# A change to a kernel

A Trainium2 kernel in raw Bass. Each change is traced through the code before it is run; then its result is given, and at the end why.

## The inputs

From the reference program:

~~~python
D_MODEL = 1024
BATCH = 1
SEQ = 128
DEPTH = 2
DEC_BATCH = 1
DEC_SEQ = 512
PAST_LEN = 128
GRID_W = 64
N_HEADS = 8
HEAD_K = 128
HEAD_V = 128
HK = N_HEADS * HEAD_K
HV = N_HEADS * HEAD_V
QKV_W = 2 * HK + HV
N_PROJ = QKV_W + HV + 4 * N_HEADS
CONV_K = 5
CHUNK = 64
POOL_WINDOWS = (2, 4, 8, 16)
N_POOL_GROUPS = 4
GC = D_MODEL // N_POOL_GROUPS
D_FF = 2816
N_EXPERTS = 8
TOP_K = 2
D_FF_E = 1408
N_DN = (DEPTH + 1) // 2
N_POOL = DEPTH // 2
N_DENSE = (DEPTH + 1) // 2
N_MOE = DEPTH // 2
ALPHA = (2.0 * DEPTH) ** 0.25
BETA_INIT = (8.0 * DEPTH) ** -0.25
EPS = 1e-6
kernel_name = 'hybrid_deltanet_pool_dit_step'
_drawn_inputs = setup_inputs
def setup_inputs(seed: int = 0) -> dict:
    key = jax.random.key(seed)
    ks = jax.random.split(key, 32)
    f32 = jnp.float32
    def nrm(k, shape, s):
        return jax.random.normal(k, shape, f32) * s
    dt = jnp.exp(jax.random.uniform(ks[12], (N_DN, 2, N_HEADS), f32, math.log(1e-3), math.log(1e-1)))
    return {
        'x_prompt': nrm(ks[0], (BATCH, SEQ, D_MODEL), 1.0),
        'x_sample': nrm(ks[1], (DEC_BATCH, DEC_SEQ, D_MODEL), 1.0),
        'state_dn': nrm(ks[2], (DEC_BATCH, N_DN, 2, N_HEADS, HEAD_K, HEAD_V), 0.1),
        'c': nrm(ks[3], (DEC_BATCH, D_MODEL), 1.0),
        'c_ctx': nrm(ks[4], (D_MODEL,), 1.0),
        'ada_w': nrm(ks[5], (DEPTH, D_MODEL, 6 * D_MODEL), 0.5 * D_MODEL ** -0.5),
        'ada_b': nrm(ks[6], (DEPTH, 6 * D_MODEL), 0.02),
        'ln_g': 1.0 + nrm(ks[7], (DEPTH, 2, D_MODEL), 0.02),
        'ln_b': nrm(ks[8], (DEPTH, 2, D_MODEL), 0.02),
        'dn_w_in': nrm(ks[9], (N_DN, D_MODEL, N_PROJ), D_MODEL ** -0.5),
        'dn_conv': nrm(ks[10], (N_DN, CONV_K, QKV_W), CONV_K ** -0.5),
        'dn_a_log': jnp.log(jax.random.uniform(ks[11], (N_DN, 2, N_HEADS), f32, 1.0, 16.0)),
        'dn_dt_bias': dt + jnp.log(-jnp.expm1(-dt)),
        'dn_norm_g': 1.0 + nrm(ks[13], (N_DN, HEAD_V), 0.02),
        'dn_w_out': nrm(ks[14], (N_DN, HV, D_MODEL), HV ** -0.5 * BETA_INIT),
        'pool_w': nrm(ks[15], (N_POOL, N_POOL_GROUPS, GC, GC), GC ** -0.5 * BETA_INIT),
        'pool_b': nrm(ks[16], (N_POOL, D_MODEL), 0.02),
        'pool_scale': 1.0 + nrm(ks[17], (N_POOL, D_MODEL), 0.02),
        'ffn_w_gu': nrm(ks[18], (N_DENSE, D_MODEL, 2 * D_FF), D_MODEL ** -0.5),
        'ffn_w_down': nrm(ks[19], (N_DENSE, D_FF, D_MODEL), D_FF ** -0.5 * BETA_INIT),
        'moe_router': nrm(ks[20], (N_MOE, D_MODEL, N_EXPERTS), D_MODEL ** -0.5),
        'moe_w_gu': nrm(ks[21], (N_MOE, N_EXPERTS, D_MODEL, 2 * D_FF_E), D_MODEL ** -0.5),
        'moe_w_down': nrm(ks[22], (N_MOE, N_EXPERTS, D_FF_E, D_MODEL), D_FF_E ** -0.5 * BETA_INIT),
    }
def setup_inputs(seed=0):
    import zlib
    import numpy as np
    out = dict(_drawn_inputs(seed))
    spreads = {}
    factors = {'state_dn': 8.0, 'dn_norm_g': 8.0, 'pool_b': 8.0, 'pool_scale': 8.0}
    for name, (base, spread) in spreads.items():
        noise = np.random.default_rng([zlib.crc32(name.encode()), seed]).standard_normal(out[name].shape)
        drawn = base * np.exp(spread * noise) if base else spread * noise
        out[name] = __import__('jax').numpy.asarray(drawn.astype(out[name].dtype))
    for name, factor in factors.items():
        out[name] = (out[name] * factor).astype(out[name].dtype)
    return out
~~~

## The kernel

This version passes the check below. Parts that the changes do not touch are left out, as marked.

~~~python
from contextlib import ExitStack
import numpy as np
import concourse.bass as bass
from concourse import mybir
F32 = mybir.dt.float32
F32R = mybir.dt.float32r
I32 = mybir.dt.int32
U32 = mybir.dt.uint32
ALU = mybir.AluOpType
ACT = mybir.ActivationFunctionType
AX = mybir.AxisListType
P = 128
# ... lines 13 to 16 left out
H = 8
# ... lines 18 to 30 left out
CHUNKS = 4
# ... lines 32 to 93 left out
def backbone(nc, A, out_prompt, out_sample, out_state, mod_dram, xs_dram, ys_dram, xpark, combo_dram):
    with ExitStack() as ctx:
# ... lines 96 to 137 left out
        before = sb("before", [P, 3, T, 12])
# ... lines 139 to 275 left out
        names = """consts_in x_in small_in once_ps cond_ready ada_ps ada_sb bias_in mod_out mod_zero
            slot_free modcol_ready xt_ps xt_ready xh_ready xl_ready z_ready gate_step gate_act q_k_v_ps conv_in conv_step
            silu_done tok_ps sq_done v_ready ss_ps chunk_high chunk_low_dve chunk_low_pool wm_step ss_done rn_step qkn head_ps qkT_ready
# ... lines 279 to 286 left out
        S = {n: sem(n) for n in names}
# ... lines 288 to 298 left out
        ring_of[0].base = 8 + CHUNKS * H + OUT_SLOTS
# ... lines 300 to 342 left out
        def _(sp):
# ... lines 344 to 382 left out
            def chunk_fill(q):
                hd, c = q // CHUNKS, ORDER[q % CHUNKS]
# ... lines 385 to 398 left out
            out_ring.base = KD + CHUNKS * H
# ... lines 400 to 411 left out
            for q in range(RING, 2 + CHUNKS):
                chunk_fill(q)
            for hd in range(H):
                for b, ahead in enumerate((2, 3, None, 4, 5)):
                    i = 2 * (BURSTS * hd + b) + RING
                    ada_loads(i, min(i + 2, 2 * BURSTS * H))
                    q = CHUNKS * (hd + 1) + (ahead or 0)
                    if ahead and q < CHUNKS * H:
                        chunk_fill(q)
                    elif ahead and q < CHUNKS * H + RING:
                        k = q - CHUNKS * H
                        sp.wait_ge(S["slot_free"], 2 * (KD + CHUNKS * H + k + 1))
# ... lines 424 to 434 left out
            sp.wait_ge(S["slot_free"], 2 * RING + 2 * (KD + CHUNKS * H) + 4)
# ... lines 436 to 438 left out
            ring.base += CHUNKS * H + OUT_SLOTS
# ... lines 440 to 548 left out
        def _(pe):
# ... lines 550 to 565 left out
                        mm = pe.transpose(PP[t % 4][:, k * P:(k + 1) * P], x[:, t, k * P:(k + 1) * P], ident)
                    mm.then_inc(S["xt_ps"], 1)
            pe.wait_ge(S["x_in"], 32)
            transpose_x(0, 3)
            pe.wait_ge(S["cond_ready"], 1)
            for k in range(KD):
                s = slot(k)
                for j in range(4):
                    mm = pe.matmul(bank(6)[32 * j:32 * j + 32, :], cs[:, k, :], wring[:, s, j, :],
                                   start=(k == 0), stop=(k == KD - 1))
                mm.then_inc(S["slot_free" if k < KD - 1 else "ada_ps"], 2 if k < KD - 1 else 1)
            pe.wait_ge(S["ada_ps"], 1)
            pe.sem_inc(S["slot_free"], 2)
            ring.base += KD
            pe.wait_ge(S["mod_zero"], 1)
            pe.wait_ge(S["ada_sb"], 1)
            for c in range(4):
                mm = pe.transpose(bank(7)[:, c * P:(c + 1) * P], mod_acc(0)[:, c * P:(c + 1) * P], ident)
            mm.then_inc(S["once_ps"], 1)
            pe.wait_ge(S["modcol_ready"], 1)
            transpose_x(3, T)
            pe.wait_ge(S["consts_in"], 32)
            pe.wait_ge(S["small_in"], 16 * 8)
            for t in range(T):
                pe.wait_ge(S["xt_ready"], max(t + 1, 2))
                pe.wait_ge(S["xt_upper"], max(t + 1, 2))
                for k in range(KD):
                    mm = pe.matmul(bank(2)[:, 32 * t:32 * t + 32], xT[:, k, t * P:(t + 1) * P], wab[:, k, :],
                                   start=(k == 0), stop=(k == KD - 1))
            mm.then_inc(S["once_ps"], 2)
            def tiles(j):
                return slice(j * P, (j + 1) * P)
            def blk(t):
                return slice(HB * t, HB * t + HB)
            def mm5(dst, lhs, rhs, sig):
                for t in range(T):
                    mm = pe.matmul(dst[:, tiles(t)], lhs(t), rhs(t), start=True, stop=True)
                mm.then_inc(S[sig], 1)
            def project(h, lo, hi):
                for i in range(lo, hi):
                    pos, k = i // UNITS, i % UNITS
                    b0, b1 = proj_banks(h, pos)
                    q = CHUNKS * h + pos
                    if k == 0:
                        if pos == 0:
                            pe.wait_ge(S["chunk_low_pool"], h + 1)
                        else:
                            pe.wait_ge(S["chunk_low_dve"], 3 * h + pos)
                        if pos == 0 and h:
                            pe.wait_ge(S["ex_ready"], 2 * h)
                            pe.wait_ge(S["v_ready"], h)
                        elif pos:
                            pe.wait_ge(S["conv_in"], 3 * h + pos)
                    hi, lo = chunk_hi(q)[:, k, :], chunk_of(wring_lo, q)[:, k, :]
                    for n, (w, xs) in enumerate(((hi, xh), (hi, xl), (lo, xh))):
                        for side, b in enumerate((b0, b1)):
                            mm = pe.matmul(bank(b)[:, 0:HALF], w, xs[:, k, HALF * side:HALF * (side + 1)],
                                           start=(k == 0 and n == 0), stop=(k == KD - 1 and n == 2))
                            if k == 0 and (pos or h == 1) and n == 0 and side == 0:
                                mm.then_inc(S["slot_free"], 2)
                    if k == KD - 1:
                        mm.then_inc(S["q_k_v_ps"], 1)
            def mod_burst(b):
                k, out = b % KD, bank(1 + 2 * (b % 2))
                for i in (2 * b, 2 * b + 1):
                    pe.wait_ge(ada_in[i % RING], 16 * (i // RING + 1))
                if b >= 2:
                    pe.wait_ge(S["ada_sb"], b)
                if b % BURSTS < 2 and b >= BURSTS:
                    pe.wait_ge(S["z_ready"], 2 * (b // BURSTS) + 2)
                if b % BURSTS == 2 and b > BURSTS:
                    pe.wait_ge(S["oT_ready"], b // BURSTS + 1)
                for j in range(4):
                    mm = pe.matmul(out[32 * j:32 * j + 32, :], cs[:, k, :], ada_buf(2 * b + j // 2)[:, j % 2, :],
                                   start=True, stop=True)
# ... lines 641 to 646 stand in the diff
            def k_tokens(h):
                pe.wait_ge(S["silu_done"], 3 * h + 1)
                pe.wait_ge(S["conv_in"], 3 * h + 3)
                for t in range(T):
                    mm = pe.transpose(PP[2][:, tiles(t)], cv[:, 2, tok(t):tok(t) + P], ident)
                    if t == 0 and h:
                        mm.then_inc(S["slot_free"], 2)
                mm.then_inc(S["tok_ps"], 1)
            def k_columns(h):
                pe.wait_ge(S["qkn"], h + 1)
                pe.wait_ge(S["ex_ready"], 2 * h + 1)
                for t in range(T):
                    mm = pe.transpose(PP[3][:, tiles(t)], kn[:, tiles(t)], ident)
                mm.then_inc(S["head_ps"], 1)
            def gram_k(h):
                pe.wait_ge(S["qkT_ready"], h + 1)
                pe.wait_ge(S["ex_ready"], 2 * h + 2)
                mm5(PP[2], lambda t: kT_of(h)[:, tiles(t)], lambda t: kT_of(h)[:, tiles(t)], "gram_ps")
            def gram_q(h):
                pe.wait_ge(S["silu_done"], 3 * h + 2)
                mm5(PP[3], lambda t: kT_of(h)[:, tiles(t)], lambda t: q_tile(h, t), "gram_ps")
            def decay(h, i):
                if h == 0 and i == 0:
                    pe.wait_ge(S["mask_ready"], 2)
                    pe.wait_ge(S["gate_act"], 6)
                pe.wait_ge(S["gm_ready"], 4 * h + 2 * i + 2)
                if i:
                    pe.wait_ge(S["qkn"], h + 1)
                for part in (slice(0, 3 * P), slice(3 * P, NT)):
                    out = PP[3 - i][:, part] if part.start == 0 else PP[3 - i][:, 512:512 + NT - 3 * P]
                    pe.matmul(out, strict_mask[:, i, :], span_high[:, i, part], start=True, stop=False)
                    mm = pe.matmul(out, strict_mask[:, i, :], span_low[:, i, part], start=False, stop=True)
                mm.then_inc(S["decay_ps"], 1)
            def v_tokens(h):
                pe.wait_ge(S["silu_done"], 3 * h + 3)
                pe.wait_ge(S["gram_sb"], 2 * h + 1)
                for t in range(T):
                    mm = pe.transpose(PP[2][:, tiles(t)], cv[:, 3, tok(t):tok(t) + P], ident)
                mm.then_inc(S["tok_ps"], 1)
            def side(d, b):
                return halves(1 - b if d else b)
            def vt_level(h, lv):
                n = 2 * lv
                if n < 12:
                    pe.wait_ge(S["off_ready"], h * 12 + n + 2)
                if lv == 0:
                    if h:
                        pe.wait_ge(S["o_upd"], 18 * h)
                else:
                    pe.wait_ge(S["inv_upd"], h * 24 + upd_count(n - 1))
                for t in range(T):
                    for b in range(2):
                        for d in range(2):
                            if n < 12:
                                p = side(d, b)
                                q = halves(b) if lv else p
                                rhs = invT[p, d, blk(t)] if lv else cmd[p, IDC - N_CONST, 0:HB]
                                lhs = offd[p, d, blk(t)]
                            elif b == 0:
                                p, q = halves(1 - d), halves(d)
                                lhs, rhs = across[p, blk(t)], invT[p, d, blk(t)]
                            else:
                                continue
                            mm = pe.matmul(PP[d][q, blk(t)], lhs, rhs, start=True, stop=True)
                            if t == T - 1 and (b == 1 or n == 12):
                                mm.then_inc(S["vt_ps"], 1)
            def xy_level(h, lv):
                n = 2 * lv
                if lv == 1:
                    pe.wait_ge(S["inv_init"], h + 1)
                    pe.wait_ge(S["inv_swapped"], h + 1)
                    pe.wait_ge(S["gram_sb"], 2 * h + 2)
                    pe.wait_ge(S["v_ready"], h + 1)
                    pe.wait_ge(S["ss_done"], 2 * h + 2)
                pe.wait_ge(S["vt_sb"], h * 12 + n)
# ... lines 722 to 753 left out
            out_ring.base = KD + CHUNKS * H
# ... lines 755 to 760 left out
            def out_early(lo, hi):
                for i in range(lo, hi):
                    t, h = i // 6, i % 6
                    if i == 0:
                        pe.wait_ge(S["gram_sb"], 2 * H)
                        pe.wait_ge(S["v_ready"], H)
# ... lines 767 to 826 left out
            def solve(h, k):
                for d in range(2):
                    t = tile_of(k, d)
                    if k == 0:
                        pe.wait_ge(S["v_ready"], h + 1)
# ... lines 832 to 851 left out
            def z_side(h, side, lo, hi):
                if h == H:
                    return
                q = CHUNKS * h + 3
# ... lines 856 to 866 left out
            def scan(h):
# ... lines 868 to 907 left out
                if nx:
                    v_tokens(h + 1)
# ... lines 910 to 935 left out
            v_tokens(0)
# ... lines 937 to 949 left out
            ring.base += CHUNKS * H + OUT_SLOTS
# ... lines 951 to 1181 left out
        def _(pool):
# ... lines 1183 to 1242 left out
            def chunk_low(q):
                pool.wait_ge(S["chunk_high"], q + 1)
# ... lines 1245 to 1250 left out
            chunk_low(CHUNKS)
            for h in range(H):
# ... lines 1253 to 1273 left out
                if h + 2 < H:
                    chunk_low(CHUNKS * (h + 2))
            def row_load(dst, src, signal):
                pool.dma_start(dst, src.partition_broadcast(P)).then_inc(S[signal], 16)
            pool.wait_ge(S["q_k_v_ps"], CHUNKS * H)
# ... lines 1279 to 1347 left out
        def _(act):
# ... lines 1349 to 1376 left out
            def chunk_high(q):
                s, n = (KD + q) % RING, (KD + q) // RING + 1
                for half in slot_loaded[s]:
                    act.wait_ge(half, 32 * n)
                if q >= 2:
                    act.wait_ge(S["slot_free"], 2 * RING + 2 * (KD + q - 1))
                act.activation(chunk_hi(q)[:, :, :], chunk_of(wring, q), ACT.Copy).then_inc(S["chunk_high"], 1)
# ... lines 1384 to 1394 left out
            chunk_high(0)
            chunk_high(1)
# ... lines 1397 to 1407 left out
            def conv_input(h, pos):
                act.wait_ge(S["q_k_v_ps"], CHUNKS * h + pos + 1)
                if h:
                    act.wait_ge(S["conv_step"], 15 * (h - 1) + 5 * (pos + 1))
                else:
                    act.wait_ge(S["pool_const"], 2)
                c = ORDER[pos]
                b0, b1 = PROJ
                act.activation(cbuf[:, c, 2:130], bank(b0)[:, 0:P], ACT.Copy)
                act.activation(cbuf[:, c, 134:6 + HALF], bank(b0)[:, P:HALF], ACT.Copy)
                act.activation(cbuf[:, c, 6 + HALF:6 + NT], bank(b1)[:, 0:HALF], ACT.Copy).then_inc(S["conv_in"], 1)
            def z_silu(h, side):
                if h == 0 or side:
                    act.wait_ge(S["q_k_v_ps"], CHUNKS * h + 4)
                else:
                    act.wait_ge(S["z_side"], h)
                if h >= 5 and side == 0:
                    act.wait_ge(S["mod_out"], 32 * (4 if h == 7 else 3))
                src = bank(3) if h else bank(side)
                act.activation(oT[:, h, HALF * side:HALF * (side + 1)], src[:, 0:HALF], ACT.Silu).then_inc(S["z_ready"], 1)
            def conv_silu(h, pos):
                act.wait_ge(S["conv_step"], 15 * h + 5 * (pos + 1))
                a = cv_of(ORDER[pos], h)
                act.activation(a, a, ACT.Silu).then_inc(S["silu_done"], 1)
            def k_squares(h):
                act.wait_ge(S["tok_ps"], 2 * h + 1)
                if h:
                    act.wait_ge(S["ss_ps"], h)
                act.activation(sq[:, 0:NT], PP[2][:, 0:NT], ACT.Square).then_inc(S["sq_done"], 1)
            def q_squares(h):
                act.wait_ge(S["silu_done"], 3 * h + 2)
                act.wait_ge(S["ss_done"], 2 * h + 1)
                act.activation(sq, cv_of(0, h), ACT.Square).then_inc(S["sq_done"], 1)
            def k_columns(h):
                act.wait_ge(S["head_ps"], h + 1)
                act.activation(kT_of(h), PP[3][:, 0:NT], ACT.Copy).then_inc(S["qkT_ready"], 1)
            def grams(h, i):
                act.wait_ge(S["gram_ps"], 2 * h + i + 1)
                if h:
                    if i:
                        act.wait_ge(S["w_step"], 2 * h)
                    else:
                        act.wait_ge(S["a_step"], 2 * h)
                act.activation(qk if i else kk, PP[2 + i][:, 0:NT], ACT.Copy).then_inc(S["gram_sb"], 1)
            def decays(h, i):
                act.wait_ge(S["decay_ps"], 2 * h + i + 1)
                if h and i == 0:
                    act.wait_ge(S["wm_step"], 2 * h)
                d = 1 - i
                for t in range(T):
                    at = t * P if t < 3 else 512 + (t - 3) * P
                    ins = act.activation(ex[:, i, t * P:(t + 1) * P], PP[3 - i][:, at:at + P], ACT.Exp,
                                         bias=gates5[:, LB, t, h + 8 * d:h + 8 * d + 1])
                ins.then_inc(S["ex_ready"], 1)
            def v_tokens(h):
                act.wait_ge(S["tok_ps"], 2 * h + 2)
                act.activation(v_of(h), PP[2][:, 0:NT], ACT.Copy).then_inc(S["v_ready"], 1)
            def vt_copy(h, n):
                d = n % 2
                act.wait_ge(S["vt_ps"], h * 14 + (n + 1))
                rows_of = slice(0, P) if n < 12 else halves(d)
                act.activation(vt[rows_of, d, :], PP[d][rows_of, 0:NC], ACT.Copy).then_inc(S["vt_sb"], 1)
            def out_square(h):
                act.wait_ge(S["o_upd"], 18 * (h + 1))
                if h:
                    act.wait_ge(S["sso_done"], 2 * (h - 1) + 1)
                act.activation(sqo, oacc, ACT.Square).then_inc(S["sqo_done"], 1)
            def inversion(h):
                nx = h + 1 < H
                if h:
                    act.wait_ge(S["s_read_ps"], 8 * h)
                    act.wait_ge(S["s_upd"], 6 * h)
                for d in range(2):
                    act.dma_start(state[:, d, :], A["state_dn"][0, 0, d, h]).then_inc(S["state_in"], 16)
                if not nx:
                    act.wait_ge(S["combo_step"], 3)
                    act.dma_start(combo_dram[15:19, :].rearrange("r (p i) -> p r i", p=P), ln0_combo[:, :, :]).then_inc(S["ln0_in"], 16)
                vt_copy(h, 2)
                vt_copy(h, 3)
                if nx:
                    conv_input(h + 1, 0)
                vt_copy(h, 4)
                vt_copy(h, 5)
                vt_copy(h, 6)
                vt_copy(h, 7)
                if nx:
                    chunk_high(CHUNKS * (h + 1) + 2)
                vt_copy(h, 8)
                vt_copy(h, 9)
                if nx:
                    conv_input(h + 1, 1)
                vt_copy(h, 10)
                vt_copy(h, 11)
# ... lines 1501 to 1511 stand in the diff
                if h == 5:
                    act.wait_ge(S["mod_out"], 96)
                    for i, c in enumerate((4, 3)):
                        act.dma_start(ln0_raw[:, 2 * i:2 * i + 2, :],
                                      mod_dram[0, :, c * D:(c + 1) * D].rearrange("r (p i) -> p r i", p=P)).then_inc(S["ln0_in"], 16)
                    for i, src in enumerate((A["ln_g"][0, 0], A["ln_b"][0, 0])):
                        act.dma_start(ln0_raw[:, 4 + i, :], src.rearrange("(p i) -> p i", p=P)).then_inc(S["ln0_in"], 16)
            def scan(h):
                nx = h + 1 < H
                def new_values(k):
                    for d in range(2):
                        act.wait_ge(S["solve_ps"], h * 10 + (2 * k + d + 1))
                        if h or k:
                            act.wait_ge(S["s_add_ps"], h * 10 + 2 * (k - 1) + (d + 1))
                        act.activation(vnew[:, d, :], add_bank(d)[:, 2 * P:3 * P], ACT.Copy).then_inc(S["vn_ready"], 1)
# ... lines 1527 to 1532 stand in the diff
                    act.activation(state_new[:, d, :], add_bank(d)[:, 0:P], ACT.Copy).then_inc(S["sp_ready"], 1)
                if nx:
                    decays(h + 1, 0)
                new_values(1)
                for d in range(2):
                    act.wait_ge(S["sp_ready"], h * 2 + (d + 1))
                    act.dma_start(out_state[0, 0, d, h], state_new[:, d, :]).then_inc(S["state_out"], 16)
                if nx:
                    decays(h + 1, 1)
                    k_columns(h + 1)
# ... lines 1543 to 1559 stand in the diff
            conv_input(0, 0)
            chunk_high(2)
            conv_input(0, 1)
            chunk_high(3)
            conv_silu(0, 0)
            conv_input(0, 2)
            act.wait_ge(S["once_ps"], 6)
            cum = bank(6)[:, 0:240].rearrange("p (s q) -> p s q", s=3)
            act.activation(gates5[:, EG:EG + 3, :, :].rearrange("p s t h -> p s (t h)"), cum, ACT.Exp)\
                .then_inc(S["gate_act"], 1)
            k_squares(0)
            conv_silu(0, 1)
            act.wait_ge(S["gate_step"], 11)
            decays(0, 0)
            decays(0, 1)
            k_columns(0)
            grams(0, 0)
            conv_silu(0, 2)
            grams(0, 1)
            z_silu(0, 0)
            z_silu(0, 1)
            v_tokens(0)
            q_squares(0)
            chunk_high(CHUNKS)
            chunk_high(CHUNKS + 1)
            for h in range(H):
                inversion(h)
                scan(h)
            act.wait_ge(S["state_out"], 32 * H + 1)
            def slot_row(tile):
                if isinstance(tile, int):
                    return tile * P
                return tile.with_bounds(min_val=0, max_val=SLOTS - 1) * P
            def ffn(l):
                f = F[l]
                ring_v = ring_of[l]
                def high(k, s, e=0, per=0):
                    nk = half_rows(k, s)
                    w = 256 if k in (10, 11) else 512
                    hs = (2 * k + s) % HALVES
                    act.wait_ge(slot_loaded[ring_v.slot(k)][s], ring_v.loaded(k, e, per))
                    act.activation(whi[:, hs, 0:nk, 0:w], wring[:, ring_v.slot(k), 2 * s:2 * s + nk, 0:w], ACT.Copy)\
                        .then_inc(S["slot_hi"], 1)
                def high_after(m, e, c, n):
                    if m < 24:
                        j, s = m // 4, m % 4
                        if s < 3:
                            act.wait_ge(f["half_done"], c * 28 + n * (3 * j + s + 1))
                        else:
                            act.wait_ge(f["gu_ps"], c * 6 + n * (j + 1))
                    else:
                        a, s = (m - 24) // 6, (m - 24) % 6
                        if s < 5:
                            act.wait_ge(f["half_done"], c * 28 + n * (18 + 5 * a + s + 1))
                        else:
                            act.wait_ge(f["down_ps"], c * 2 + n * (a + 1))
                    k = (m + 4) // 2
                    if k < 18:
                        high(k, m % 2, e, 18)
                    elif l or e == 0:
                        nk, w, hs = 2, 512, (m + 4) % HALVES
                        act.wait_ge(slot_loaded[ring_v.slot(k)][m % 2], ring_v.loaded(k, e, 18))
                        act.activation(whi[:, hs, :, :], wring[:, ring_v.slot(k), 2 * (m % 2):2 * (m % 2) + 2, :], ACT.Copy)\
                            .then_inc(S["slot_hi"], 1)
                def load_tokens(n, c, first=0):
                    with act.Fori(first, n) as t:
                        act.dma_start(xs_stage[:, bass.ds(t, 1), :].rearrange("p a d -> p (a d)"),
                                      xs_dram[bass.ds(slot_row(c + t), P), :])\
                            .then_inc(f["xs_in"], 16)
                def xs_high(i, t, g, b):
                    act.wait_ge(f["xsT_ps"], 2 * (i + t) + (g + 1))
                    act.activation(xTh[:, 4 * g:4 * g + 4, t * P:(t + 1) * P],
                                   bank(b).rearrange("p (k t) -> p k t", k=4), ACT.Copy).then_inc(f["xTh_ready"], 1)
                def h_high(q0, n, j):
                    nk = 2 if j < 5 else 1
# ... lines 1635 to 1769 left out
        def _(dve):
# ... lines 1771 to 1804 left out
            def chunk_low(q):
                dve.wait_ge(S["chunk_high"], q + 1)
# ... lines 1807 to 1835 left out
            def conv(h, pos, lo, hi):
                c = ORDER[pos]
                a = cv_of(c, h)
                for j in range(lo, hi):
                    wcol = convw[:, j, h + 8 * c:h + 8 * c + 1]
                    if j == 0:
                        dve.wait_ge(S["conv_in"], 3 * h + pos + 1)
                        if h and c == 1:
                            dve.wait_ge(S["tok_ps"], 2 * h - 1)
                            dve.wait_ge(S["sq_done"], 2 * h - 1)
                        elif h and c == 2:
                            dve.wait_ge(S["tok_ps"], 2 * h)
                        ins = dve.tensor_scalar(a, cbuf[:, c, 0:644], wcol, None, ALU.mult)
                    else:
                        dve.wait_ge(S["conv_step"], 15 * h + (5 * pos + j))
                        ins = dve.scalar_tensor_tensor(a, cbuf[:, c, j:j + 644], wcol, a, ALU.mult, ALU.add)
                    ins.then_inc(S["conv_step"], 1)
# ... lines 1853 to 1867 left out
            def a_blocks(h, d):
                dve.wait_ge(S["ex_ready"], 2 * h + d + 1)
                dve.wait_ge(S["gram_sb"], 2 * h + 1)
                if h:
                    dve.wait_ge(S["off_ready"], 12 * h)
                    dve.wait_ge(S["inv_upd"], 24 * h)
                a, k2 = per_tile(ex[:, d, :]), per_tile(kk)
                for b in range(2):
                    r = halves(b)
                    dve.tensor_tensor(per_block(adiag[halves(1 - b if d else b), d, :]), a[r, :, r], k2[r, :, r], ALU.mult)
                lo, hi = halves(1 - d), halves(d)
                dve.tensor_tensor(per_block(across[lo, :]), a[lo, :, hi], k2[lo, :, hi], ALU.mult).then_inc(S["a_step"], 1)
# ... lines 1880 to 1907 left out
                    dve.tensor_scalar(xinv[p, d, :, q], per_block(PP[d][p, 0:NC]), -1.0, None, ALU.mult).then_inc(S["inv_upd"], 1)
                    return
                dve.wait_ge(S["upd_y_ps"], h * 10 + (n - 1))
                if n < 10:
                    dve.tensor_tensor(inv[:, d, :], inv[:, d, :], PP[2 + d][:, 0:NC], ALU.subtract).then_inc(S["inv_upd"], 1)
                else:
                    for b in range(2):
                        p = halves(b)
                        ins = dve.tensor_tensor(xinv[p, d, :, p], per_block(inv[p, d, :]), per_block(PP[2 + d][p, 0:NC]), ALU.subtract)
                    ins.then_inc(S["inv_upd"], 1)
            def out_sums(h):
                dve.wait_ge(S["sqo_done"], h + 1)
                dve.tensor_reduce(ss[:, 5, :], per_tile(sqo), AX.X, ALU.add).then_inc(S["sso_done"], 1)
                dve.wait_ge(S["sso_done"], h * 2 + 1)
                dve.wait_ge(S["ss_done"], 2 * h + 2)
                dve.scalar_tensor_tensor(ss[:, 6, :], ss[:, 5, :], 1.0 / P, ss[:, 2 + h % 2, :], ALU.mult, ALU.add)\
                    .then_inc(S["sso_done"], 1)
            def out_gated(h):
                dve.wait_ge(S["rno_step"], h + 1)
                dve.tensor_tensor(per_tile(oacc), per_tile(oacc), col_bc(ss[:, 7, :].rearrange("p (t o) -> p t o", o=1)), ALU.mult)\
                    .then_inc(S["og_step"], 1)
            def out_columns(h):
                dve.wait_ge(S["ogT_ps"], h + 1)
                dve.wait_ge(S["z_ready"], 2 * h + 2)
                for cols, src in ((slice(0, 512), bank(1)), (slice(512, NT), bank(3)[:, 0:P])):
                    ins = dve.scalar_tensor_tensor(oT[:, h, cols], src, ngcol[:, 0:1], oT[:, h, cols], ALU.mult, ALU.mult)
                ins.then_inc(S["oT_ready"], 1)
            def mod_add(b):
                add_mod(b + 1, bank(1 + 2 * (b % 2)))
            def ln0_rows():
                def both(i):
                    return ln0_raw[:, 4 + i:5 + i, :].to_broadcast([P, 2, KD])
                dve.wait_ge(S["ln0_in"], 64)
                for i in range(2):
                    dve.scalar_tensor_tensor(ln0_combo[:, 2 * i:2 * i + 2, :], ln0_raw[:, 0:2, :], 1.0, both(i), ALU.add, ALU.mult)\
                        .then_inc(S["combo_step"], 1)
                dve.wait_ge(S["combo_step"], 2)
                dve.tensor_tensor(ln0_combo[:, 2:4, :], ln0_combo[:, 2:4, :], ln0_raw[:, 2:4, :], ALU.add).then_inc(S["combo_step"], 1)
            def inversion(h):
                nx = h + 1 < H
                if h:
                    out_sums(h - 1)
                if not nx:
                    ln0_rows()
                weights(h, 0)
                weights(h, 1)
                q_sums(h)
                mod_add(BURSTS * h)
                swapped_start(h)
                update(h, 0)
                update(h, 1)
                update(h, 2)
                update(h, 3)
                if nx:
                    chunk_low(CHUNKS * (h + 1) + 1)
                if h:
                    out_gated(h - 1)
                mod_add(BURSTS * h + 1)
                update(h, 4)
                update(h, 5)
                if h:
                    out_columns(h - 1)
                mod_add(BURSTS * h + 2)
                update(h, 6)
                update(h, 7)
                if nx:
                    chunk_low(CHUNKS * (h + 1) + 2)
                    conv(h + 1, 0, 0, 3)
                mod_add(BURSTS * h + 3)
                update(h, 8)
                update(h, 9)
                if nx:
                    conv(h + 1, 0, 3, 5)
                mod_add(BURSTS * h + 4)
                update(h, 10)
# ... lines 1983 to 1993 stand in the diff
                def o_step(ins):
                    done[0] += 1
                    ins.then_inc(S["o_upd"], 1)
                def tile_of(k, d):
                    return k if d == 0 or k == 0 else T - k
                def right_sides(k):
                    for d in range(2):
                        t = tile_of(k, d)
                        tt = slice(t * P, (t + 1) * P)
                        dve.wait_ge(S["s_read_ps"], h * 8 + (2 * (k - 1) + 2))
                        dve.wait_ge(S["v_ready"], h + 1)
                        dve.scalar_tensor_tensor(rhs[:, d, :], read_bank(d)[:, 0:P], gates5[:, MINUS_EG, t, h + 8 * d:h + 8 * d + 1],
                                                 v_of(h)[:, tt], ALU.mult, ALU.add).then_inc(S["rhs_ready"], 1)
                    if k == 1 and h:
                        dve.wait_ge(S["ogT_ps"], h)
                    for d in range(2):
                        t = tile_of(k, d)
                        tt = slice(t * P, (t + 1) * P)
                        eg = gates5[:, EG, t, h + 8 * d:h + 8 * d + 1]
                        if k <= 2:
                            o_step(dve.tensor_scalar(oacc[:, tt], read_bank(d)[:, P:2 * P], eg, None, ALU.mult))
                        else:
                            dve.wait_ge(S["o_upd"], h * 18 + done[0])
                            o_step(dve.scalar_tensor_tensor(oacc[:, tt], read_bank(d)[:, P:2 * P], eg, oacc[:, tt], ALU.mult, ALU.add))
                def new_states(k):
                    for d in range(2):
                        t = tile_of(k, d)
                        dve.wait_ge(S["s_add_ps"], h * 10 + (2 * k + d + 1))
                        if k == 1:
                            dve.wait_ge(S["state_in"], h * 32 + 32)
                        else:
                            dve.wait_ge(S["s_upd"], h * 6 + (2 * (k - 2) + d + 1))
                        dve.scalar_tensor_tensor(state[:, d, :], state[:, d, :], gates5[:, EL, t, h + 8 * d:h + 8 * d + 1],
                                                 add_bank(d)[:, 0:P], ALU.mult, ALU.add).then_inc(S["s_upd"], 1)
                def outputs(k):
                    for d in range(2):
                        t = tile_of(k, d)
                        tt = slice(t * P, (t + 1) * P)
                        out = add_bank(d)[:, P:2 * P]
                        dve.wait_ge(S["s_add_ps"], h * 10 + (2 * k + d + 1))
                        if k == 0:
                            dve.wait_ge(S["sp_ready"], h * 2 + (d + 1))
                        if k == 0 and d == 0:
                            o_step(dve.tensor_copy(oacc[:, tt], out))
                        else:
                            dve.wait_ge(S["o_upd"], h * 18 + done[0])
                            o_step(dve.tensor_tensor(oacc[:, tt], oacc[:, tt], out, ALU.add))
# ... lines 2041 to 2072 stand in the diff
                conv(0, part, 0, 5)
                chunk_low(part + 2)
            k_sums(0)
            k_normal(0)
            conv(0, 2, 0, 5)
            dve.wait_ge(S["gate_act"], 6)
            gstep(dve.tensor_tensor(gates5[:, EKB, :, :], gates5[:, BETA, :, :], gates5[:, EK, :, :], ALU.mult))
            gstep(dve.tensor_scalar(gates5[:, MINUS_EG, :, :], gates5[:, EG, :, :], -1.0, None, ALU.mult))
            a_blocks(0, 0)
            a_blocks(0, 1)
            for h in range(H):
                inversion(h)
                scan(h)
            out_sums(H - 1)
            out_gated(H - 1)
            out_columns(H - 1)
            res_n = [0]
            def rstep(ins):
                res_n[0] += 1
                ins.then_inc(S["res_step"], 1)
                return res_n[0]
            dve.wait_ge(S["x_in"], 64)
            def residual0(n, t):
                cols = slice(512 * n, 512 * n + 512)
                tmp = res1 if t % 2 else res0
                dve.wait_ge(S["res_ps"], T * n + t + 1)
                v = rstep(dve.tensor_tensor(tmp, bank(out_bank(n, t)), g1_rows[1 if t else 0][:, cols], ALU.mult))
                dve.wait_ge(S["res_step"], v)
                v = rstep(dve.scalar_tensor_tensor(x[:, t, cols], x[:, t, cols], ALPHA, tmp, ALU.mult, ALU.add))
                dve.wait_ge(S["res_step"], v)
                dve.bn_stats(lnst[:, t, n, :], x[:, t, cols]).then_inc(S["ln_step"], 1)
            def h_row(t):
                h, r = h_tile[:, t % 2, :], 1 if t else 0
                dve.wait_ge(S["ln_rstd"], 2 * t + 2)
                if t == 0:
                    dve.wait_ge(S["ln0_rows_in"], 64)
                elif t >= 2:
                    dve.wait_ge(F[0]["xsT_ps"], 2 * (t - 1))
                dve.scalar_tensor_tensor(h, x[:, t, :], lnmv[:, t, 0:1], sc2[:, r, :], ALU.subtract, ALU.mult).then_inc(S["h_tiles"], 1)
                dve.wait_ge(S["h_tiles"], 2 * t + 1)
                dve.scalar_tensor_tensor(h, h, rstd[:, 1, t:t + 1], sh2[:, r, :], ALU.mult, ALU.add).then_inc(S["h_tiles"], 1)
            def x_normal(t):
                xt = x[:, t, :]
                if t == 0:
                    dve.wait_ge(S["ln0_in"], 112)
                dve.scalar_tensor_tensor(xt, xt, lnmv[:, t, 0:1], ln0_g, ALU.subtract, ALU.mult).then_inc(S["ln0_x"], 1)
                dve.wait_ge(S["ln0_x"], 2 * t + 1)
                dve.scalar_tensor_tensor(xt, xt, rstd[:, 1, t:t + 1], ln0_b, ALU.mult, ALU.add).then_inc(S["ln0_x"], 1)
            def add_y(e, a, t):
                b = t if a == 0 or t > 1 else 5 + t
                i = (2 * e + a) * T + t
                cols = slice(512 * a, 512 * a + 512)
                dve.wait_ge(F[0]["down_ps"], i + 1)
                if i:
                    dve.wait_ge(S["ffn_res"], i)
                dve.tensor_tensor(res1, bank(b), g2_rows[1 if t else 0][:, a, :], ALU.mult).then_inc(F[0]["y_copied"], 1)
                dve.wait_ge(F[0]["y_copied"], i + 2)
                dve.scalar_tensor_tensor(x[:, t, cols], x[:, t, cols], 1.0 if e else ALPHA, res1, ALU.mult, ALU.add)\
                    .then_inc(S["ffn_res"], 1)
                if e and a:
                    y_stats(t, a)
            def y_stats(t, a):
                dve.wait_ge(S["ffn_res"], (2 + a) * T + t + 1)
                dve.bn_stats(lnst[:, t, a, :], x[:, t, 512 * a:512 * a + 512]).then_inc(S["ln_step"], 1)
            def mid_rows():
                def pair(w):
                    return raw[:, w:w + 6:5, :]
                def both(r):
                    return raw[:, r:r + 1, :].to_broadcast([P, 2, KD])
                dve.wait_ge(S["raw_in"], 16 * 8)
                dve.scalar_tensor_tensor(combo[:, G1:G1 + 2, :], pair(1), 1.0, both(10), ALU.add, ALU.mult).then_inc(S["combo_step"], 1)
                dve.scalar_tensor_tensor(combo[:, B1:B1 + 2, :], pair(1), 1.0, both(11), ALU.add, ALU.mult).then_inc(S["combo_step"], 1)
                dve.scalar_tensor_tensor(combo[:, G2:G2 + 2, :], pair(4), 1.0, both(12), ALU.add, ALU.mult).then_inc(S["combo_step"], 1)
                dve.scalar_tensor_tensor(combo[:, B2:B2 + 2, :], pair(4), 1.0, both(13), ALU.add, ALU.mult).then_inc(S["combo_step"], 1)
                dve.tensor_tensor(combo[:, GS:GS + 2, :], pair(2), both(15), ALU.mult).then_inc(S["combo_step"], 1)
# ... lines 2148 to 2494 left out
~~~

## The check

Each version is built for the chip and then run in the instruction-level simulator with its race detector on. The run must end, and the outputs must be finite and agree with the reference within bounds. A version can fail by a data race, a semaphore race, a deadlock, NaN or inf, wrong values, a read of memory that it has not written, or a refusal by the build. The simulator fills memory that was never written with NaN and refuses most reads of bytes that still belong to an earlier tile.

## Change 1, to the kernel above

~~~diff
--- before.py
+++ after.py
@@ -641,6 +641,7 @@
                 mm.then_inc(S["ada_ps"], 1)
             def q_square_sums(h):
                 pe.wait_ge(S["sq_done"], 2 * h + 2)
+                pe.wait_ge(S["v_ready"], h + 1)
                 for t in range(T):
                     mm = pe.matmul(PP[2][:, 500 + t:501 + t], sq[:, tok(t):tok(t) + P], cm[:, ONES, 0:1], start=True, stop=True)
                 mm.then_inc(S["ss_ps"], 1)
@@ -1501,11 +1502,10 @@
                 if nx:
                     chunk_high(CHUNKS * (h + 1) + 3)
                     conv_silu(h + 1, 0)
-                    conv_input(h + 1, 2)
                 vt_copy(h, 12)
                 vt_copy(h, 13)
-                if h + 2 < H:
-                    chunk_high(CHUNKS * (h + 2))
+                if nx:
+                    conv_input(h + 1, 2)
                 for g in range(1, 6):
                     if out_head(g) == h:
                         store_mod(g)
@@ -1527,6 +1527,10 @@
                 if nx:
                     k_squares(h + 1)
                 new_values(0)
+                if nx:
+                    conv_silu(h + 1, 1)
+                if h + 2 < H:
+                    chunk_high(CHUNKS * (h + 2))
                 for d in range(2):
                     act.wait_ge(S["s_add_ps"], h * 10 + (d + 1))
                     act.wait_ge(S["state_out"], h * 32 + 1)
@@ -1543,17 +1547,16 @@
                 new_values(2)
                 if nx:
                     grams(h + 1, 0)
-                    conv_silu(h + 1, 1)
+                    conv_silu(h + 1, 2)
+                    z_silu(h + 1, 0)
                 new_values(3)
                 if nx:
-                    z_silu(h + 1, 0)
                     grams(h + 1, 1)
-                    conv_silu(h + 1, 2)
+                    q_squares(h + 1)
+                    v_tokens(h + 1)
                 new_values(4)
                 if nx:
-                    v_tokens(h + 1)
                     z_silu(h + 1, 1)
-                    q_squares(h + 1)
                 if h + 2 < H:
                     chunk_high(CHUNKS * (h + 2) + 1)
                 out_square(h)
@@ -1983,11 +1986,12 @@
                 update(h, 11)
                 if nx:
                     chunk_low(CHUNKS * (h + 1) + 3)
-                    conv(h + 1, 1, 0, 3)
+                    conv(h + 1, 1, 0, 4)
                 update(h, 12)
                 update(h, 13)
                 if nx:
-                    conv(h + 1, 1, 3, 5)
+                    conv(h + 1, 1, 4, 5)
+                    conv(h + 1, 2, 0, 1)
             def scan(h):
                 nx = h + 1 < H
                 done = [0]
@@ -2041,32 +2045,29 @@
                 if nx:
                     k_sums(h + 1)
                 right_sides(1)
+                if nx:
+                    conv(h + 1, 2, 1, 2)
                 outputs(0)
                 if nx:
                     k_normal(h + 1)
-                if nx:
-                    conv(h + 1, 2, 0, 1)
+                    conv(h + 1, 2, 2, 3)
                 new_states(1)
                 outputs(1)
                 if nx:
-                    conv(h + 1, 2, 1, 2)
+                    conv(h + 1, 2, 3, 4)
                 right_sides(2)
                 if nx:
-                    conv(h + 1, 2, 2, 3)
+                    conv(h + 1, 2, 4, 5)
                 new_states(2)
                 outputs(2)
-                if nx:
-                    conv(h + 1, 2, 3, 4)
                 right_sides(3)
                 if nx:
                     a_blocks(h + 1, 0)
                 new_states(3)
                 outputs(3)
                 if nx:
-                    conv(h + 1, 2, 4, 5)
+                    a_blocks(h + 1, 1)
                 right_sides(4)
-                if nx:
-                    a_blocks(h + 1, 1)
                 outputs(4)
                 assert done[0] == 18
             for part in range(2):
~~~

### Trace

1. Hunks.
- PE `q_square_sums`: adds `v_ready >= h+1`.
- ACT inversion: `conv_input(h+1,2)` goes behind `vt_copy` 12/13, and `chunk_high(4(h+2))` leaves.
- ACT scan, first part: `conv_silu(h+1,1)` and `chunk_high(4(h+2))` follow `new_values(0)`.
- ACT scan, second part: `conv_silu(h+1,2)` and `z_silu(h+1,0)` precede `new_values(3)`. `q_squares` then `v_tokens` precede `new_values(4)`.
- DVE inversion: q conv is split 4+1, and v conv tap 0 is added.
- DVE scan: v conv taps 1 to 4 move forward, and `a_blocks(h+1,1)` moves before `right_sides(4)`.

2. Does swapping `q_squares` and `v_tokens` expose PP[2]? PE `v_tokens` fills columns 0 to 639, while `q_square_sums` writes columns 500 to 504, inside tile 3. Formerly `sq_done` 2h+2 came after the ACT copy. Now it precedes the copy, so `sq_done` alone would permit an overwrite. The added `pe.wait_ge(S["v_ready"], h + 1)` orders it. For h=0 ACT still issues `v_tokens(0)` first, so the value is 1. For h=1 it is 2, and for h=7 it is 8. The ACT copy needs `tok_ps` 2h+2 from PE `v_tokens`, not from the sums, so these lines form no cycle.

3. Are sq's readers finished? `k_squares(h+1)` fills sq, and `q_squares(h+1)` waits `ss_done` 2h+3, the count after `k_sums(h+1)` at the head of DVE scan. It also waits `silu_done` 3h+5, raised by `conv_silu(h+1,1)` earlier on ACT. Both are met before `new_values(4)`.

4. Convolution counts, head 1: q taps bring `conv_step` from 20 to 25. Tap 4 waits 15+5+4=24, which the first four taps supply. Then v tap 0 makes 26, tap 1 waits 26, and tap 4 waits 29 and makes 30. `conv_silu(1,1)` waits 25 and `conv_silu(1,2)` waits 30. Head 7 ends at 120. All increments come from strict-FIFO DVE, so crossing 25 into 26 is no ambiguity.

5. May v tap 0 run at the end of inversion? Its waits are `conv_in` 3(h+1)+3 and `tok_ps` 2(h+1). The first comes from ACT behind `vt_copy(h,13)`, which needs no DVE work after that tap. The second says PE has read the old v tile. DVE's next action, `k_sums`, already depended through `k_squares` and `k_tokens` on the same `conv_in`, so no new blocker appears. The last trip has `nx` false and skips all this.

6. Can late `conv_input(h+1,2)` block PE before vt 12? `k_tokens` waits `conv_in` 3(h+1)+3. If it stood before vt level 12, ACT and PE would lock. Its position is left out. `k_tokens` writes PP[2], which `update(h,11)` and its neighbours read, without naming `inv_upd`; that wait is on `vt_level` n=12. A place after that level fits the printed waits. This is an inference, not a closure.

7. `chunk_high(4(h+2))`, h=0: q=8 waits 2·RING+2(KD+7), chunks 0 to 6 released. Chunk 6 is released by `k_tokens(1)`, whose `tok_ps` is already required by the earlier `k_squares(1)`. Order of q remains 6, 7, 8, 9. Pool sees it later. Nothing printed makes `new_values(0)` depend on Pool work past that point, though Pool's loop body is left out.

8. Early v conv and SiLU against `new_values(3)`: taps end after `right_sides(2)`, which needs state update 1 and thus ACT `new_values(1)`, issued earlier. PE `v_tokens` waits `silu_done` 3h+6 and `gram_sb` 2h+3, both now before `new_values(3)`.

9. Does ACT `v_tokens` before `new_values(4)` lock or clobber? PE's `v_tokens(h+1)` must not lie behind work needing `vn_ready` of k=4. Its surroundings are left out. `right_sides(4)` still reads `v_of(h)` while ACT writes `v_of(h+1)`; safety requires different buffers. The h argument suggests alternation, but the definition is left out. Likewise `z_silu(h+1,0)` needs `z_side` h+1 before PE requires `vn_ready` of k=3; that line is unseen too.

10. `a_blocks(h+1,1)`: `ex_ready` 2h+4 is raised before `new_values(2)`, and `gram_sb` 2h+3 before `new_values(3)`. `inv_upd` 24(h+1) and `off_ready` 12(h+1) guard old data. ACT `new_values(4)` waits for `right_sides(4)`, behind this block, but none of the block's waits comes from after it. Free of a cycle.

11. Weighing: the riskiest new access is the sums writing columns 500 to 504 beside the v copy, closed by the new `v_ready` wait. Printed counts agree. The residual risk is a deadlock from unseen PE placement, above all `z_side` and `v_tokens`, with a `v_of` race behind it. The forecast is a pass.

Verdict before the run: it passes the check (chance of passing: 73 in 100).

### Result

The version passed the check. It also gave the right result on a Trainium2 chip.

## Why change 1 passed

A near version failed with a data race:

~~~text
PsumBankConflict: PSUM bank conflict (core 0): PE WRITE(pp2) and the earlier Activation READ(pp2) both use PSUM bank 4, partitions 0-31, and nothing orders them: the earlier instruction is Activation instruction #142 and engine PE is only synchronized with Activation instructions through #141.
Prior Instruction I-16139 : ACT Activation wait:S[tok_ps]>=4 out=[dt.float32@scratch_set+12184:[[15388, 128], [1, 640]]] in=[dt.float32@pp2_set:[[1024, 128], [1, 640]], 0, 1, 0] func=ActivationFunctionType.Copy  update:S[v_ready]++1
[cut]
~~~

From that version to this one:

~~~diff
--- before.py
+++ after.py
@@ -642,4 +642,5 @@
             def q_square_sums(h):
                 pe.wait_ge(S["sq_done"], 2 * h + 2)
+                pe.wait_ge(S["v_ready"], h + 1)
                 for t in range(T):
                     mm = pe.matmul(PP[2][:, 500 + t:501 + t], sq[:, tok(t):tok(t) + P], cm[:, ONES, 0:1], start=True, stop=True)
@@ -1553,7 +1554,7 @@
                     grams(h + 1, 1)
                     q_squares(h + 1)
+                    v_tokens(h + 1)
                 new_values(4)
                 if nx:
-                    v_tokens(h + 1)
                     z_silu(h + 1, 1)
                 if h + 2 < H:
~~~

The weak place is PP[2] between two PE users. `v_tokens` on PE fills its 640 columns and ACT copies them out, raising `v_ready`. `q_square_sums` then writes columns 500 to 504, which sit in the first 512 columns, so in the bank that the copy also reads.

Before the change ACT issued `v_tokens(h + 1)` ahead of `q_squares(h + 1)`, so for those heads the `sq_done` wait also covered the copy. The change puts `q_squares` first, and `sq_done` no longer says anything about the copy. The line that restores the order is `pe.wait_ge(S["v_ready"], h + 1)`.

The near version lacked that wait and had `v_tokens(h + 1)` after `new_values(4)`. Its message names the ACT copy with `wait:S[tok_ps]>=4` and `update:S[v_ready]++1`, which is `v_tokens(1)`, against a PE write of pp2 in bank 4. The writer's instruction is not printed; likely it is the matmul of `q_square_sums(1)`.

The rule is in the message and in the Trainium skill's PSUM page: two engines on the same bank and quadrant need an order between them. The move of the copy ahead of `new_values(4)` may order the pair too: the message has PE synchronized through #141, which is likely the second activation of `new_values(4)`, and the moved copy stands before it. Neither the wait alone nor the move alone was run.

The trace in hindsight. The forecast was right. Step 2 decided it: it found that `sq_done` alone would permit the overwrite and closed it with the `v_ready` wait, with values 1, 2 and 8 that recount correctly.

Step 6 says "`k_tokens` writes PP[2], which `update(h,11)` and its neighbours read". The branch reads `PP[2 + d]`; with `d` as the parity of n, as `vt_copy` prints it, update 11 reads PP[3] and update 10 reads PP[2].

Steps 6, 7 and 9 rested in part on left-out lines: the place of `k_tokens`, Pool's loop, the PE surroundings of `v_tokens`, `z_side` and `v_of`. The result settles that the run ends, and the race detector reports nothing there.

To carry over. When two instructions on one engine swap places, check every wait elsewhere on the later one's semaphore that also stood in for the other's completion, above all where both concern one PSUM bank.
